# A change to a kernel

A Trainium2 kernel in Tile. Each change is traced through the code before it is run; then its result is given, and at the end why.

## The inputs

From the reference program:

~~~python
D_MODEL = 1024
BATCH = 1
SEQ = 256
DEPTH = 1
N_HEADS_A = 8
HEAD_DIM = 64
N_KV_GROUPS = 2
Q_PER_GROUP = N_HEADS_A // N_KV_GROUPS
D_ATTN = N_HEADS_A * HEAD_DIM
D_KV = N_KV_GROUPS * HEAD_DIM
CMP_BLOCK = 32
CMP_STRIDE = 16
CMP_HIDDEN = 256
SLC_BLOCK = 64
N_SELECT = 16
N_LOCAL = 2
WINDOW = 512
Q_CHUNK = 128
ATTN_SCALE = HEAD_DIM ** -0.5
NEG = -1e30
FORCE_SCORE = 1e4
D_RNN = D_MODEL
N_RNN_BLOCKS = 16
RNN_BLOCK = D_RNN // N_RNN_BLOCKS
CONV_WIDTH = 4
LRU_C = 8.0
D_FF = 4 * D_MODEL
EPS = 1e-6
IN_SIZES = (D_ATTN, D_KV, D_KV, D_KV, D_KV, D_KV, D_KV, N_HEADS_A * 3, D_RNN, D_RNN, D_MODEL, D_MODEL)
IN_SPLITS = tuple(int(v) for v in np.cumsum(IN_SIZES)[:-1])
D_IN = int(sum(IN_SIZES))
NA_HEADS = 8
NB_HEADS = 8
NB_KV_HEADS = 2
GRID_W = 64
NA_KH_MAX = 8
NA_KW = 16
WIN = 128
BLOCK = 128
ROPE_THETA = 10000.0
D_FF_2 = 2816
WIDTH_A = NA_HEADS * HEAD_DIM
WIDTH_BQ = NB_HEADS * HEAD_DIM
WIDTH_BKV = NB_KV_HEADS * HEAD_DIM
_drawn_inputs = setup_inputs
def setup_inputs(seed=0):
    out = dict(first_inputs(seed))
    for name, value in second_inputs(seed + 1).items():
        if name != "x":
            out[name + "_2"] = value
    return out
def setup_inputs(seed=0):
    import zlib
    import numpy as np
    out = dict(_drawn_inputs(seed))
    spreads = {}
    factors = {'norm1_w': 6.506,
     'cmp_pos_k': 8.0,
     'cmp_pos_v': 3.28,
     'conv_b': 3.733,
     'lru_b_a': 8.0,
     'lru_b_i': 8.0,
     'norm2_w': 2.992,
     'ffn1_norm_2': 6.591,
     'mix_norm_2': 8.0,
     'na_rpb_2': 6.469,
     'sink_logit_2': 8.0,
     'ffn2_norm_2': 7.382,
     'final_norm_2': 2.737}
    for name, (base, spread) in spreads.items():
        noise = np.random.default_rng([zlib.crc32(name.encode()), seed]).standard_normal(out[name].shape)
        drawn = base * np.exp(spread * noise) if base else spread * noise
        out[name] = __import__('jax').numpy.asarray(drawn.astype(out[name].dtype))
    for name, factor in factors.items():
        out[name] = (out[name] * factor).astype(out[name].dtype)
    return out
~~~

## The kernel

This version passes the check below. Parts that the changes do not touch are left out, as marked.

~~~python
import numpy as np
import concourse.bacc as bacc
import concourse.bass as bass
import concourse.tile as tile
from concourse import mybir
from concourse.bass_utils import run_bass_kernel_spmd
F32 = mybir.dt.float32
F32R = mybir.dt.float32r
AF = mybir.ActivationFunctionType
ALU = mybir.AluOpType
AX = mybir.AxisListType
P = 128
T = 256
D = 1024
KD = D // P
DFF1 = 4096
DFF2 = 2816
# ... lines 18 to 25 stand in the diff
        self.pieces = []
        self.loc = {}
        self.fresh = True
    def add(self, key, name, rows, cols):
        w = sum(n for _, n in cols)
        room = PIECE if len(self.pieces) > EARLY else PIECE // 2
        if self.fresh or not self.pieces or self.pieces[-1][0] + w > room:
            self.pieces.append([0, []])
            self.fresh = False
        p = self.pieces[-1]
        self.loc[key] = (len(self.pieces) - 1, p[0], w)
        p[1].append((name, rows, cols))
        p[0] += w
    def close(self):
        self.fresh = True
    def chunks(self):
        out, i, n = [], 0, len(self.pieces)
        while i < n:
            c = 1 if i < SINGLE else 2
# ... lines 45 to 58 left out
def _constants():
    p = np.arange(P)
    out = {}
    out["ident"] = np.eye(P)
# ... lines 63 to 111 left out
        parts.append(np.asarray(a[n][0]).reshape(16, P).T)
    w2k = np.asarray(a["cmp_k_w2"][0])
    w2v = np.asarray(a["cmp_v_w2"][0])
    for h in range(2):
        parts += [w2k[h * P:(h + 1) * P], w2k[h * P:(h + 1) * P]]
    for h in range(2):
        parts.append(w2v[h * P:(h + 1) * P])
    return first, np.ascontiguousarray(np.concatenate(parts, 1))
NVEC = 14 * 8
NVEC2 = 32 + 256 + 128
CONST = _constants()
CONST_1 = ("causal", "cmp_add", "cmp_ok", "kcmask", "vcmask", "sum2")
# ... lines 124 to 134 stand in the diff
    def buf(self, k):
        while len(self.bufs) <= k // 4:
            self.bufs.append(self.big(f"{self.name}_{len(self.bufs)}", F32R, (P, 2, 4, T)))
        return self.bufs[k // 4]
    def both(self, k):
        return self.buf(k)[:, :, k % 4, :]
    def tile(self, k):
        return [self.buf(k)[:, a, k % 4, :] for a in range(2)]
    def pair(self, p):
        q = 2 * p % 4
        return [self.buf(2 * p)[:, a, q:q + 2, :] for a in range(2)]
class Prog:
    def __init__(self, nc, tc, ctx_pools, d, dbg=None):
# ... lines 148 to 151 left out
        self.groups = []
        self.n_wide = 0
    def step(self, fn, blocks=()):
        for key, name, rows, cols in blocks:
            self.plan.add(key, name, rows, cols)
        self.steps.append((fn, [b[0] for b in blocks]))
    def prepare(self):
# ... lines 159 to 162 left out
        for ci, ch in enumerate(self.chunks):
# ... lines 164 to 167 left out
            for i in ch:
                self.chunk_of[i] = (ci, x)
# ... lines 170 to 173 left out
        self.n_dma = 0
        self.n_split = 0
        self.hi_ins = []
        self.lo_ins = []
        self.x_ins = []
        self.raw_ins = []
    def load_to(self, c):
        while self.n_dma <= min(c, len(self.chunks) - 1):
            ci = self.n_dma
            o, w = self.off[ci]
            if ci >= SINGLE or ci % (4 if ci < EARLY else 2) == 0:
                pool = "big" if ci < SINGLE else "raw"
# ... lines 186 to 194 stand in the diff
    def split_to(self, i):
        nc = self.nc
        while self.n_split <= min(i, len(self.plan.pieces) - 1):
            p = self.n_split
            ci, x = self.chunk_of[p]
            self.load_to(max(ci + 2, SINGLE))
            w = self.plan.pieces[p][0]
            src = self.raw[ci][:, x:x + w]
            hi = self.pools["whi"].tile([P, PIECE], F32R, tag="whi", name=f"whi{p}")
# ... lines 204 to 214 stand in the diff
            self.n_split += 1
    def wt(self, key):
        p, o, w = self.plan.loc[key]
        self.split_to(p + 2)
        hi, lo = self.split[p]
        return hi[:, o:o + w], lo[:, o:o + w]
    def behind(self, ins, before):
        self.tc.add_manual_dep(ins.ins, before.ins.name, mybir.DependencyInfo(mybir.DependencyClass.NoSync, mybir.DependencyReason.DATA),
                               reason="order")
        return ins
    def table(self, group, **kw):
        ins = self.nc.scalar.activation(**kw)
        if not self.groups or self.groups[-1][0] != group:
            self.groups.append((group, []))
        if len(self.groups) > 1:
            for before in self.groups[-2][1]:
# ... lines 231 to 236 stand in the diff
        return self.pools["big"].tile(list(shape), dt, tag="big", name=name)
    def tmp(self, name, dt=F32, n=512, tag="tmp"):
        return self.pools["tmp"].tile([P, n], dt, tag=tag, name=name)
    def small(self, shape, name, dt=F32):
        return self.pools["sm"].tile(list(shape), dt, tag="sm" + str(int(np.prod(shape[1:]))), name=name)
    def mm3(self, out, wh, wl, xh, xl, start, stop):
        mm = self.nc.tensor.matmul
        for r, (a, b) in enumerate(((xh, wh), (xh, wl), (xl, wh))):
            mm(out, a, b, start=start and r == 0, stop=stop and r == 2, skip_group_check=True)
# ... lines 246 to 252 stand in the diff
        mm(bank[:, :T], wl, x[:, 0, :], start=False, stop=stop, skip_group_check=True)
    def banks(self, name):
        out = []
        for nn in range(2):
            tag = WIDE[self.n_wide % len(WIDE)]
            self.n_wide += 1
            out.append(self.ps(tag, f"{name}_{nn}"))
        return out
    def fold(self, out, bs):
        for nn, b in enumerate(bs):
            o = out[:, nn * T:(nn + 1) * T]
            self.nc.scalar.activation(out=o, in_=b[:, T:], func=AF.Copy)
            self.nc.vector.tensor_tensor(out=o, in0=b[:, :T], in1=o, op=ALU.add)
    def split2(self, hi, lo, src, scale=1.0):
        nc = self.nc
        if isinstance(scale, float) and scale == 1.0:
            nc.scalar.activation(out=hi, in_=src, func=AF.Copy)
            nc.vector.tensor_tensor(out=lo, in0=src, in1=hi.bitcast(F32), op=ALU.subtract)
        else:
            nc.scalar.activation(out=hi, in_=src, func=AF.Copy, scale=scale)
            nc.vector.scalar_tensor_tensor(out=lo, in0=src, scalar=scale, in1=hi.bitcast(F32), op0=ALU.mult, op1=ALU.subtract)
    def fm(self, tag, name, nk, npair, x, evac, rows=None, cols=None, lead=2, hold=2, after=None):
# ... lines 275 to 277 left out
        def part(p, k0, k1):
            blocks = [((tag, k, n), name, rows(k), cols(n)) for k in range(k0, k1) for n in (2 * p, 2 * p + 1)]
            def fn():
                if k0 == 0:
                    st[p] = self.banks(f"{tag}_{p}")
                for k in range(k0, k1):
                    for nn in range(2):
                        wh, wl = self.wt((tag, k, 2 * p + nn))
                        self.mm_wide(st[p][nn], wh, wl, x(k), k == 0, k == nk - 1)
# ... lines 287 to 306 left out
def build(nc, tc, d, out, es, dbg=None):
    pools = {}
    def pool(name, bufs, space=None):
        kw = {"space": space} if space is not None else {}
        pools[name] = es.enter_context(tc.tile_pool(name=name, bufs=bufs, **kw))
# ... lines 312 to 326 left out
    G = Prog(nc, tc, pools, d, dbg)
    one = pools["one"]
    V = {}
    S = {}
    def keep(name, shape, dt=F32):
        t = one.tile(list(shape), dt, tag=name, name=name)
        S[name] = t
# ... lines 334 to 337 left out
    def constants(key, names):
        n = sum(CONST[k].shape[1] for k in names)
        t = one.tile([P, n], F32, tag="cst", name=key)
        o = 0
        for k in names:
            w = CONST[k].shape[1]
            S[k] = t[:, o:o + w]
            o += w
        return nc.sync.dma_start(out=t, in_=d[key])
    def both(name, shape, n=None):
        t = G.big(name, F32R, (P, 2) + tuple(shape))
        return t[:, 0], t[:, 1]
    def setup():
        hot = G.tmp("hot")
        nc.vector.memset(hot, 1.0)
        hb = G.ps("t", "hot")
        for n in (512, 384):
            nc.tensor.matmul(hb[:, :n], hot[:, :P], hot[:, :n], start=True, stop=True)
        warm = G.small((P, 1), "warm")
        nc.vector.memset(warm, 1.0)
        nc.scalar.activation(out=warm, in_=warm, func=AF.Sigmoid)
# ... lines 359 to 364 stand in the diff
        nc.sync.dma_start(out=vec, in_=d["vec"])
        for k in range(8):
            nc.sync.dma_start(out=res[:, k:k + 1, :], in_=d["x"][:, k:k + 1, :])
            G.load_to(k)
        vec2 = keep("vec2", (P, NVEC2))
        o = 0
        for k in _VEC:
            V[k] = vec[:, o:o + 8]
            o += 8
        V["pos"] = vec2[:, 0:32].rearrange("p (k j) -> p k j", k=2)
        V["w2k"] = vec2[:, 32:288].rearrange("p (h c) -> p h c", h=2)
        V["w2v"] = vec2[:, 288:416].rearrange("p (h c) -> p h c", h=2)
        S["u0"] = Parts(G.big, "u0")
        for k in range(8):
            h, l = S["u0"].tile(k)
            w = V["norm1"][:, k:k + 1]
            if k:
                hi = nc.scalar.activation(out=h, in_=res[:, k, :], func=AF.Copy, scale=w)
# ... lines 383 to 385 left out
            G.x_ins.append((hi, lo))
    def rstd_of(ss, name, n=2, add=EPS):
        v = G.small((P, n), "v_" + name)
        nc.vector.tensor_scalar(out=v, in0=ss, scalar1=1.0 / D, scalar2=add, op0=ALU.mult, op1=ALU.add)
        r = G.small((P, n), "rs_" + name)
        S["pow"] = nc.gpsimd.tensor_tensor(out=r, in0=v, in1=S["mhalf"][:, :n], op=ALU.pow)
        return r
    def sumsq_acc(key, p, src, scale=None):
        if p == 0:
            S[key] = pools["half"].tile([P, 512], F32, tag="half", name=key)
            dst = S[key]
        else:
            dst = G.tmp(f"{key}_{p}")
        if scale is None:
            nc.scalar.activation(out=dst, in_=src, func=AF.Square)
        else:
            for k in range(2):
                nc.scalar.activation(out=dst[:, k * T:(k + 1) * T], in_=src[:, k * T:(k + 1) * T], func=AF.Square,
                                     scale=scale[:, k:k + 1])
        if p:
            nc.vector.tensor_tensor(out=S[key], in0=S[key], in1=dst, op=ALU.add)
    def sumsq_cols(keys):
# ... lines 408 to 421 stand in the diff
    def two(rb):
        return rb[:, None, :].to_broadcast([P, 2, T])
    def pair(t, p):
        return t[:, 2 * p:2 * p + 2, :]
    def v2(b):
        return b.rearrange("p (k t) -> p k t", k=2)
    def norm_in(key, wkey, acc):
        def nxt(p):
            if p == 0:
                S[key] = Parts(G.big, key)
            for k in (2 * p, 2 * p + 1):
                G.split2(*S[key].tile(k), S["res"][:, k, :], V[wkey][:, k:k + 1])
            sumsq_acc(acc, p, pair(S["res"], p).rearrange("p k t -> p (k t)"))
        return nxt
    def norm_fin(acc, name, copy=False):
        with tc.high_priority():
            v = sumsq_cols([acc])[:, 0, :, 0]
            if copy:
                ss = G.small((P, 2), "ssc" + name)
                nc.vector.tensor_copy(ss, v)
                v = ss
            r = rstd_of(v, name)
            norm_row(r, name)
    def norm_row(r, name):
        S["col" + name] = r
        S["rb" + name] = bcast(r, name)
    G.step(setup)
    xu = lambda k: S["u0"].both(k)
    def norm0():
        G.behind(nc.sync.dma_start(out=keep("ident", (P, P)), in_=d["ident"]), G.raw_ins[9])
        for p in range(4):
            if p == 0:
# ... lines 454 to 463 stand in the diff
        nc.vector.tensor_tensor(out=v2(kv), in0=v2(b), in1=two(S["rbA"]), op=ALU.mult)
        S["cmpA"] = G.big("cmpA", shape=(P, 4, 512))
        src = S["cmpA"][:, 0:2, :].rearrange("p g (k t) -> p g k t", k=2)
        S["cmp_src"] = src
        kv3 = kv.rearrange("p (k t) -> p k t", k=2)
        for g in range(2):
            nc.gpsimd.dma_start(out=src[0:64, g], in_=kv3[64 * g:64 * g + 64])
            S["kv_ins"] = nc.gpsimd.dma_start(out=src[64:128, g, :, 0:T - 1], in_=kv3[64 * g:64 * g + 64, :, 1:T])
    HALF = (slice(0, 64), slice(64, 128))
    def put_q(q, t):
        for s in range(2):
            own, other = HALF[s], HALF[1 - s]
# ... lines 476 to 484 left out
    def ev_q(p, b):
        if p == 0:
            S["q"] = G.big("q_1", F32R, (P, 2, 4, T))
        t = G.tmp(f"q{p}")
        nc.vector.scalar_tensor_tensor(out=v2(t), in0=v2(b), scalar=-0.125, in1=two(S["rbA"]), op0=ALU.mult, op1=ALU.mult)
        put_q(lambda s: S["q"][:, s, 2 * p:2 * p + 2, :], v2(t))
    def ev_k(p, b):
        t = G.big("k_1", F32R, (P, 2048))
        S["kh"] = t[:, 0:1024].rearrange("p (s b t) -> p s b t", s=2, b=2)
        S["kl"] = t[:, 1024:2048].rearrange("p (s b t) -> p s b t", s=2, b=2)
        t = G.tmp("k_sb")
        nc.vector.tensor_tensor(out=v2(t), in0=v2(b), in1=two(S["rbA"]), op=ALU.mult)
# ... lines 497 to 504 stand in the diff
        S["vh"], S["vl"] = (t[:, 768 * a:768 * a + 768].rearrange("p (i b c) -> p i b c", i=2, b=2) for a in range(2))
        for v in (S["vh"], S["vl"]):
            nc.gpsimd.memset(v[:, :, :, 64:128].bitcast(F32), 0.0)
        gts = keep("gates", (P, 2, 24))
        hc = G.small((P, 2), "halfcol")
        nc.vector.tensor_scalar(out=hc, in0=S["colA"], scalar1=0.5, scalar2=None, op0=ALU.mult)
        banks = [G.ps("g", f"vg{i}") for i in range(2)]
        for k in range(8):
            wh, wl = G.wt(("vg", k))
            xh, xl = S["u0"].tile(k)
            for i in range(2):
                sl = slice(i * P, (i + 1) * P)
                G.mm3(banks[i][:, :280], wh, wl, xh[:, sl], xl[:, sl], k == 0, k == 7)
        for i in range(2):
            for br in range(2):
                h, l = (S[key][:, i, br].rearrange("p (u c) -> p u c", u=3)[:, 0:3:2, :] for key in ("vh", "vl"))
                src = banks[i][:, br * P:(br + 1) * P].rearrange("p (g c) -> p g c", g=2)
                G.split2(h, l, src, S["colA"][:, i:i + 1])
            nc.scalar.activation(out=gts[:, i, :], in_=banks[i][:, 256:280], func=AF.Tanh, scale=hc[:, i:i + 1])
        nc.vector.tensor_scalar(out=gts, in0=gts, scalar1=1.0, scalar2=0.5, op0=ALU.add, op1=ALU.mult)
# ... lines 525 to 534 left out
    def cmp_x():
        t = G.big("cmpB", F32R, (P, 2, 16, 64))
        S["cxs"] = t
        for kv in range(2):
# ... lines 539 to 544 left out
            pos = V["pos"][:, kv, None, :, None].to_broadcast([P, 2, 16, 1])
            G.split2(h[:, :, :, 15:16], l[:, :, :, 15:16], pos)
    def cmp_w1(q):
        kv, j0 = q // 4, 4 * (q % 4)
        def fn():
# ... lines 550 to 552 left out
            for j in range(j0, j0 + 4):
                w = G.wt(("cw1", kv, j))
                for r in range(2):
                    nc.tensor.matmul(b[:64, :], S["cxs"][:, kv, j, :], w[r], start=j == 0 and r == 0, stop=j == 15 and r == 1,
                                     skip_group_check=True)
# ... lines 558 to 561 left out
        G.step(fn, [(("cw1", kv, j), ("cmp_k_w1", "cmp_v_w1")[kv], [(j * P, P)], [(0, T)]) for j in range(j0, j0 + 4)])
    def cmp_hT():
# ... lines 564 to 574 left out
        for g in range(2):
            nc.vector.tensor_tensor(out=h3[:, :, g, 0:15], in0=h3[:, :, g, 0:15], in1=pos.to_broadcast([P, 4, 15]), op=ALU.add)
    def cmp_fin():
# ... lines 578 to 580 left out
        nc.vector.scalar_tensor_tensor(out=u, in0=u, scalar=1.0, in1=hid, op0=ALU.add, op1=ALU.mult)
        nc.scalar.activation(out=u, in_=u, func=AF.Tanh, scale=float(np.sqrt(2.0 / np.pi)))
        nc.vector.scalar_tensor_tensor(out=hid, in0=u, scalar=1.0, in1=hid, op0=ALU.add, op1=ALU.mult)
    def cmp_w2():
        hid = S["cmp_hid"]
        rep = G.tmp("cmp_rep")[:, :256].rearrange("p (h r c) -> p h r c", h=2, r=4)
        nc.vector.tensor_copy(rep, hid[:, 1, :, None, :].to_broadcast([P, 2, 4, 32]))
# ... lines 588 to 590 left out
        for ht in range(2):
            nc.tensor.matmul(b[:, 64:128], rep[:, ht].rearrange("p r c -> p (r c)"), V["w2v"][:, ht, :],
                             start=ht == 0, stop=ht == 1, skip_group_check=True)
        kc = b[:, 0:32].rearrange("p (s n) -> p s n", s=2)
        kl = G.small((P, 32), "kcl").rearrange("p (s n) -> p s n", s=2)
# ... lines 596 to 598 left out
        nc.vector.tensor_tensor(out=vc.rearrange("p (s c) -> p s c", s=8), in0=b[:, None, 64:128].to_broadcast([P, 8, 64]),
                                in1=S["vcmask"][:, :, None].to_broadcast([P, 8, 64]), op=ALU.mult)
# ... lines 601 to 607 left out
    def cmp_attn():
        b = G.ps("s", "cmps")
        for i in range(2):
            for j in range(4):
                for s in range(2):
                    o = i * 256 + j * 64 + s * 32
                    nc.tensor.matmul(b[:, o:o + 32], S["q"][:, s, j, i * P:(i + 1) * P], S["kc"][:, s, :], start=True, stop=True,
                                     skip_group_check=True)
        t = G.tmp("cmpt", n=256)
        b3 = b.rearrange("p (a u n) -> p a u n", u=2, n=16)
        nc.vector.tensor_tensor(out=t.rearrange("p (a n) -> p a n", n=16), in0=b3[:, :, 0, :],
                                in1=S["cmp_add"].rearrange("p (a n) -> p a n", n=16), op=ALU.add)
        nc.vector.tensor_tensor(out=t.rearrange("p (a n) -> p a n", n=16), in0=t.rearrange("p (a n) -> p a n", n=16),
                                in1=b3[:, :, 1, :], op=ALU.add)
        t3 = t.rearrange("p (a n) -> p a n", n=16)
        mx = G.small((P, 16), "cmpm")
        nc.vector.tensor_reduce(out=mx, in_=t3, axis=AX.X, op=ALU.min)
        nc.vector.tensor_tensor(out=t3, in0=t3, in1=mx[:, :, None].to_broadcast([P, 16, 16]), op=ALU.subtract)
        G.table("exp", out=t, in_=t, func=AF.Exp, scale=-1.0)
        nc.vector.tensor_tensor(out=t, in0=t, in1=S["cmp_ok"], op=ALU.mult)
        sm = G.small((P, 16), "cmpsum")
        nc.vector.tensor_reduce(out=sm, in_=t3, axis=AX.X, op=ALU.add)
        nc.vector.tensor_scalar(out=sm, in0=sm, scalar1=1e-20, scalar2=None, op0=ALU.max)
        rc = G.small((P, 16), "cmprc")
        nc.vector.reciprocal(rc, sm)
        f = G.small((P, 16), "cmpf")
# ... lines 634 to 637 left out
        nc.vector.tensor_tensor(out=t3, in0=t3, in1=f[:, :, None].to_broadcast([P, 16, 16]), op=ALU.mult)
        pt = G.ps("t", "cmppt")
        for i in range(2):
            nc.tensor.transpose(pt[:, i * P:(i + 1) * P], t[:, i * P:(i + 1) * P], S["ident"])
        G.split2(S["pch"], S["pcl"], pt[:, :T])
    def scores2(name, q, kh, kl):
        bs = [G.ps("s", f"S{name}{s}") for s in range(2)]
        for s in range(2):
            for i in range(2):
                o = slice(i * T, i * T + T)
                nc.tensor.matmul(bs[s][:, o], q(s, i), kh(s), start=True, stop=False, skip_group_check=True)
                nc.tensor.matmul(bs[s][:, o], q(s, i), kl(s), start=False, stop=True, skip_group_check=True)
        return bs
    def softmax(name, segs, post):
        n = len(segs)
        nm = G.small((P, n), "nm" + name)
        for c, (t, b, mask, on_act) in enumerate(segs):
            nc.vector.tensor_tensor_reduce(out=t, in0=b, in1=mask, scale=1.0, scalar=3e38, op0=ALU.add, op1=ALU.min,
                                           accum_out=nm[:, c:c + 1])
        fin = post(nm)
        sm = G.small((P, n), "sm" + name)
        for c, (t, b, mask, on_act) in enumerate(segs):
            G.table("exp", out=t, in_=t, func=AF.Exp, scale=-1.0, bias=nm[:, c:c + 1], accum_out=sm[:, c:c + 1])
        f = fin(sm)
        for c, (t, b, mask, on_act) in enumerate(segs):
            if on_act:
                nc.scalar.activation(out=t, in_=t, func=AF.Copy, scale=f[:, c:c + 1])
            else:
                nc.vector.tensor_scalar(out=t, in0=t, scalar1=f[:, c:c + 1], scalar2=None, op0=ALU.mult)
    def probs_T(name, tiles, dst):
        for s in range(2):
            pt = G.ps("t", f"pt{name}{s}")
            ts = tiles(s)
            for e, t in enumerate(ts):
                nc.tensor.transpose(pt[:, e * P:(e + 1) * P], t, S["ident"])
# ... lines 673 to 677 left out
    def nsa_scores(u, j):
# ... lines 679 to 686 left out
        for s in range(2):
            for o, i, keys in parts:
                nc.tensor.matmul(o(s), qs(s, i), keys(kh[:, s]), start=True, stop=False, skip_group_check=True)
                nc.tensor.matmul(o(s), qs(s, i), keys(kl[:, s]), start=False, stop=True, skip_group_check=True)
# ... lines 691 to 700 left out
        def fin(sm):
            f = G.small((P, 2 * n), "f" + nm_)
# ... lines 703 to 708 left out
    def nsa_T(br, j):
# ... lines 710 to 712 left out
        else:
            w = S[f"at1{j}"]
# ... lines 715 to 719 left out
    def nsa_pv(br, p):
# ... lines 721 to 724 left out
        for kb in range(2):
            for s in range(2):
                for a, x in TERMS:
                    pt = S["pt", br][s][x].rearrange("p (j t) -> p j t", j=2)
                    nc.tensor.matmul(o[:, :, P:] if kb else o, vs[a][:, kb, br, 64 * s:64 * s + 128], pt[:, :, T:] if kb else pt[:, :, :T],
                                     start=br + kb + s + a + x == 0, stop=br + kb + s == 3 and x == 1, skip_group_check=True)
    def nsa_cmp_pv(j):
        o = S["o1"][:, (j % 2) * T:(j % 2) * T + T]
        for a, x in ((S["vch"], S["pch"]), (S["vcl"], S["pch"]), (S["vch"], S["pcl"])):
            nc.tensor.matmul(o, a[:, j * P:(j + 1) * P], x, start=False, stop=False, skip_group_check=True)
    def nsa_out(p):
        G.split2(*(pair(S["q"][:, a], p) for a in range(2)), v2(S["o1"]))
    def rnn_prep():
        pr = keep("rp", (P, 4, 8))
        cc, ta, tb, tc_ = (pr[:, i, :] for i in range(4))
        G.behind(nc.gpsimd.tensor_scalar(out=ta, in0=V["lam"], scalar1=-1.0, scalar2=None, op0=ALU.mult), S["pow"])
        nc.vector.tensor_tensor(out=tb, in0=ta, in1=V["lam"], op=ALU.min)
        G.table("sigmoid", out=tc_, in_=tb, func=AF.Sigmoid, scale=-1.0)
        G.table("sigmoid", out=tb, in_=tb, func=AF.Sigmoid)
        nc.vector.reciprocal(tc_, tc_)
        nc.gpsimd.tensor_tensor(out=tb, in0=tb, in1=tc_, op=ALU.mult)
        w = G.small((P, 8), "sp_w")
        z = G.small((P, 8), "sp_z")
        z2 = G.small((P, 8), "sp_z2")
        nc.gpsimd.tensor_scalar(out=w, in0=tb, scalar1=2.0, scalar2=None, op0=ALU.add)
# ... lines 750 to 753 left out
        for k in (17, 15, 13, 11, 9, 7, 5, 3, 1):
            nc.gpsimd.tensor_scalar(out=w, in0=w, scalar1=1.0 / k, scalar2=None, op0=ALU.add)
# ... lines 756 to 758 left out
        nc.gpsimd.tensor_tensor(out=cc, in0=w, in1=ta, op=ALU.add)
        S["cc"] = cc
    def ev_xr(p, b):
# ... lines 762 to 764 left out
        t2 = G.tmp(f"xr{p}")
        nc.vector.tensor_tensor(out=v2(t2), in0=v2(b), in1=two(S["rbA"]), op=ALU.mult)
        x2 = v2(t2)
        for tt in range(2):
            t = 2 * p + tt
            nc.scalar.activation(out=xc[:, t, :], in_=x2[:, tt, :], func=AF.Identity, scale=V["conv3"][:, t:t + 1],
                                 bias=V["conv_b"][:, t:t + 1])
            for s in range(1, 4):
                nc.vector.scalar_tensor_tensor(out=xc[:, t, s:], in0=x2[:, tt, :T - s], scalar=V[f"conv{3 - s}"][:, t:t + 1],
                                               in1=xc[:, t, s:], op0=ALU.mult, op1=ALU.add)
# ... lines 775 to 777 left out
    def lru(p):
        def fn():
            if p == 0:
                S["ra"], S["rt"] = G.big("ra"), G.big("rt")
            for t in (2 * p, 2 * p + 1):
                b = G.ps("s", f"lru{t}")
                for m in range(2):
                    wh, wl = G.wt(("lru", t, m))
                    G.mmx(b[:, m * T:(m + 1) * T], wh, wl, S["xcp"].both(t), m == 0, True)
                G.table("sigmoid", out=S["ra"][:, t, :], in_=b[:, :T], func=AF.Sigmoid, bias=V["b_a"][:, t:t + 1])
                ig = G.tmp(f"ig{t}")
                G.table("sigmoid", out=ig[:, :T], in_=b[:, T:], func=AF.Sigmoid, bias=V["b_i"][:, t:t + 1])
                nc.scalar.activation(out=S["rt"][:, t, :], in_=S["ra"][:, t, :], func=AF.Tanh, scale=S["cc"][:, t:t + 1])
# ... lines 791 to 797 left out
    def rnn_exp():
        for p in range(4):
            for t in (2 * p, 2 * p + 1):
                G.table("exp", out=S["ra"][:, t, :], in_=S["ra"][:, t, :], func=AF.Exp, scale=S["cc"][:, t:t + 1])
            sq = G.tmp(f"asq{p}")
            nc.scalar.activation(out=v2(sq), in_=pair(S["ra"], p), func=AF.Square)
            nc.vector.scalar_tensor_tensor(out=pair(S["rt"], p), in0=v2(sq), scalar=1.0, in1=pair(S["rt"], p), op0=ALU.add,
                                           op1=ALU.mult)
    def rnn_sqrt():
        for h in range(2):
            sl = slice(4 * h, 4 * h + 4)
            G.table("sqrt", out=S["rt"][:, sl, :], in_=S["rt"][:, sl, :], func=AF.Sqrt, scale=-1.0)
# ... lines 810 to 812 left out
    def rnn_gelu():
        for h in range(2):
            sl = slice(4 * h, 4 * h + 4)
            G.table("gelu", out=S["rg"][:, sl, :], in_=S["rg"][:, sl, :], func=AF.Gelu_apprx_tanh)
    def rnn_scan(p):
        sl = slice(2 * p, 2 * p + 2)
        if p == 0:
            S["rnn"] = Parts(G.big, "rnn")
        for t in (2 * p, 2 * p + 1):
            nc.vector.tensor_tensor_scan(S["xc"][:, t, :], S["ra"][:, t, :], S["xc"][:, t, :], 0.0, ALU.mult, ALU.add)
        nc.vector.tensor_tensor(out=S["rg"][:, sl, :], in0=S["xc"][:, sl, :], in1=S["rg"][:, sl, :], op=ALU.mult)
        G.split2(*S["rnn"].pair(p), S["rg"][:, sl, :])
    def ev_tanh(key):
        def ev(p, b):
            if p == 0:
# ... lines 828 to 834 stand in the diff
        queue.append(("s", 0, j_))
        if j_:
            queue.append(("t", 1, j_ - 1))
        queue += [("s", 1, j_), ("t", 0, j_)]
    queue.append(("t", 1, 3))
    values = [(br, j) for j in (1, 3) for br in range(2)]
    def take():
        kind, br, j = queue.pop(0)
        G.step(lambda: (nsa_scores if kind == "s" else nsa_T)(br, j))
    def take_values():
        br, j = values.pop(0)
        if br:
            G.step(lambda: [nsa_cmp_pv(e) for e in (j - 1, j)])
        G.step(lambda: nsa_pv(br, j // 2))
        if br:
            G.step(lambda: nsa_out(j // 2))
    def fm1(tag, cols, p, ev, pool="g"):
        if isinstance(cols, int):
            c0 = cols
            cols = lambda n: [(c0 + n * P, P)]
        def fn():
            b = G.ps(pool, f"{tag}{p}")
# ... lines 857 to 863 stand in the diff
        rows = (("kcvc", lambda n: [((512, 640)[n], P)]), ("q", lambda n: [(n * 64, 64), (256 + n * 64, 64)]))
        def fn():
            S["kcvc"], S["q0"] = G.ps("g", "kcvc0"), G.ps("s", "q0")
            for k in range(8):
                ws = [(S[key][:, nn * T:(nn + 1) * T], *G.wt((tag, k, nn)), nn) for key, tag in (("kcvc", "kcvc"), ("q0", "q"))
                      for nn in range(2)]
                x = xu(k)
                for o, wh, wl, nn in ws:
                    for a in range(2):
                        nc.tensor.matmul(o, wh, x[:, a, :], start=k + nn + a == 0, stop=False, skip_group_check=True)
                for o, wh, wl, nn in ws:
                    nc.tensor.matmul(o, wl, x[:, 0, :], start=False, stop=k == 7, skip_group_check=True)
        G.step(fn, [((tag, k, n), W1, [(k * P, P)], cols(n)) for k in range(8) for tag, cols in rows for n in range(2)])
# ... lines 877 to 881 left out
    def merge(tag, wa, wb, ka, kb, xa, xb, rows_a, rows_b):
        done = []
        def mm(p, sfx, nk, x, key):
            b = G.ps("g", f"{tag}{sfx}{p}")
            for k in range(nk):
                for nn in range(2):
                    wh, wl = G.wt((tag + sfx, k, 2 * p + nn))
                    G.mmx(b[:, nn * T:(nn + 1) * T], wh, wl, x(k), k == 0 and nn == 0, k == nk - 1)
            t = pair(S[key], p)
            nc.vector.scalar_tensor_tensor(out=t, in0=t, scalar=1.0, in1=v2(b), op0=ALU.add, op1=ALU.mult)
        def fin(p):
# ... lines 893 to 895 left out
            nc.vector.tensor_tensor(out=t, in0=t, in1=pair(S["tgb"], p), op=ALU.add)
            G.split2(*S[tag].pair(p), t)
        def branch(p, sfx):
            w, nk, x, rows = ((wa, ka, xa, rows_a), (wb, kb, xb, rows_b))[sfx == "b"]
            G.step(lambda: mm(p, sfx, nk, x, "tg" + sfx),
# ... lines 901 to 907 left out
    PARTS_1 = {
        "pv": lambda n: take_values(), "q": lambda p: fm1("q", lambda n: [(n * 64, 64), (256 + n * 64, 64)], p, ev_q, "s"),
        "k": lambda p: fm1("k", lambda n: [((768, 1024)[n], P)], 0, ev_k), "vg": lambda p: vg_step(),
        "xr": lambda p: fm1("xr", 1304, p, ev_xr), "ga": lambda p: fm1("ga", 3352, p, ga), "gr": lambda p: fm1("gr", 2328, p, ev_gr),
        "gb": lambda p: fm1("gb", 4376, p, gb), "cw": cmp_w1, "lru": lru, "scan": lambda p: G.step(lambda: rnn_scan(p)),
        "ma": lambda p: m1(p, "a"), "mb": lambda p: m1(p, "b"), "at": lambda n: [take() for _ in range(n)]}
    STEPS_1 = {"q_fin": lambda: ev_q(0, S["q0"]), "norm": norm0, "kv_fin": kcvc_fin, "cst": set_consts, "prep": rnn_prep, "cmp_x": cmp_x, "cmp_hT": cmp_hT, "cmp_fin": cmp_fin, "cmp_w2": cmp_w2, "cmp_attn": cmp_attn,
               "exp": rnn_exp, "sqrt": rnn_sqrt, "bt": rnn_bt, "gelu": rnn_gelu}
    first()
    for w in ORDER_1.split():
# ... lines 918 to 921 left out
    def add_res(p, bs, fac):
        for nn, b in enumerate(bs):
            r = S["res"][:, 2 * p + nn, :]
            for a in range(2):
                nc.vector.scalar_tensor_tensor(out=r, in0=b[:, a * T:(a + 1) * T], scalar=fac, in1=r, op0=ALU.mult, op1=ALU.add)
# ... lines 927 to 931 left out
    def xof(key):
        return lambda k: S[key].both(k)
    out_proj("wo", "w_out", xof("m1"), 0.5, norm_in("u1", "norm2", "acc1"))
# ... lines 935 to 942 left out
    def fm_norm(tag, name, npair, x, evac, fin):
        st = {}
        def part(p, k0, k1, post=None):
            blocks = [((tag, k, n), name, [(k * P, P)], [(n * P, P)]) for k in range(k0, k1) for n in (2 * p, 2 * p + 1)]
            def fn():
                if k0 == 0:
                    st[p] = G.banks(f"{tag}_{p}")
                for k in range(k0, k1):
                    for nn in range(2):
                        wh, wl = G.wt((tag, k, 2 * p + nn))
                        G.mm_wide(st[p][nn], wh, wl, x(k), k == 0, k == 7)
# ... lines 954 to 964 left out
    fm_norm("w1", "mlp_w1", 16, xof("u1"), ev_mlp, lambda: norm_fin("acc1", "A", True))
    def ev_mlp2(p, bs):
# ... lines 967 to 975 left out
        sumsq_acc("acc1", p, flat)
        sumsq_acc("acc2", p, flat, V["final"][:, 2 * p:2 * p + 2])
    G.fm("w2", "mlp_w2", 32, 4, xof("hid"), ev_mlp2, lead=0)
    def norm_fin2():
        ss = G.small((P, 4), "ss2")
        nc.vector.tensor_copy(ss.rearrange("p (a i) -> p a i", a=2), sumsq_cols(["acc1", "acc2"])[:, :, :, 0])
        r3 = rstd_of(ss[:, 0:2], "f3")
        m = G.small((P, 2), "m2")
# ... lines 984 to 992 left out
    def ffn(tag, wg, wu, x, fin):
        st = {}
        def part(p, k0, k1, side, post=None):
            name = (wg, wu)[side]
            blocks = [((tag, side, k, n), name, [(k * P, P)], [(n * P, P)]) for k in range(k0, k1)
                      for n in (2 * p, 2 * p + 1)]
            def fn():
                if k0 == 0:
                    st[p, side] = G.banks(f"{tag}{side}_{p}")
                for k in range(k0, k1):
                    for nn in range(2):
                        wh, wl = G.wt((tag, side, k, 2 * p + nn))
                        G.mm_wide(st[p, side][nn], wh, wl, x(k), k == 0, k == 7)
# ... lines 1006 to 1034 left out
    nin = norm_in("u3", "mix", "acc1")
# ... lines 1036 to 1041 left out
    def bias_load():
# ... lines 1043 to 1053 left out
        G.behind(nc.gpsimd.dma_start(out=sk, in_=d["rows"][0, 0:8].partition_broadcast(P)), S["kv_ins"])
    def bias_mask():
        S["nab"] = []
        for hh, raw in enumerate(S["nar"]):
            nb = G.big(f"nab{hh}", shape=(P, 4, 6, 64))
            S["nab"].append(nb)
            nc.vector.tensor_tensor(out=nb.rearrange("p h e j -> p (h e) j"), in0=S["nacol"][:, None, :].to_broadcast([P, 24, 64]),
                                    in1=raw[:, :, ::-1], op=ALU.subtract)
    def mix_fin():
        norm_fin("acc1", "A")
# ... lines 1064 to 1080 left out
    def rope_tile(name, b, scale):
        t = G.tmp("rt" + name)[:, :T]
        nc.scalar.activation(out=t, in_=b, func=AF.Copy, scale=scale)
# ... lines 1084 to 1088 left out
        nc.vector.tensor_tensor(out=t, in0=t, in1=u, op=ALU.add)
# ... lines 1090 to 1096 left out
    def z2(tag, c, p, ev, cols=None, ks=(0, 8), post=None, pool="g"):
        cols = cols or (lambda n: [(c + n * P, P)])
        k0, k1 = ks
        def fn():
            if k0 == 0:
                S[tag, p] = G.ps(pool, f"{tag}{p}")
            b = S[tag, p]
            for k in range(k0, k1):
                for nn in range(2):
                    wh, wl = G.wt((tag, k, 2 * p + nn))
                    G.mmx(b[:, nn * T:(nn + 1) * T], wh, wl, x3(k), k == 0 and nn == 0, k == 7)
# ... lines 1108 to 1111 left out
        G.step(fn, [((tag, k, n), W2, [(k * P, P)], cols(n)) for k in range(k0, k1) for n in (2 * p, 2 * p + 1)])
    def va():
# ... lines 1114 to 1121 left out
        for k in range(8):
            xh, xl = S["u3"].tile(k)
            for c in range(2):
                wh, wl = G.wt(("va", k, c))
                for i in range(2):
                    sl = slice(i * P, (i + 1) * P)
                    G.mm3(banks[i][c][:, :320], wh, wl, xh[:, sl], xl[:, sl], k == 0, k == 7)
        for i in range(2):
            col = S["colA"][:, i:i + 1]
            b0, b1 = (banks[i][c][:, :320].rearrange("p (h c) -> p h c", c=64) for c in range(2))
            for u, j0, nh, src in ((0, 0, 3, b0[:, 0:5:2]), (1, 0, 2, b0[:, 1:5:2]), (1, 2, 2, b1[:, 0:3:2]), (0, 3, 1, b1[:, 1:2])):
                h, l = (S[key][:, i, j0:j0 + nh, 128 * u:128 * u + 64] for key in ("vah", "val"))
                G.split2(h, l, src, col)
            h, l = (S[key][:, i].rearrange("p (u c) -> p u c", u=3)[:, 0:3:2, :] for key in ("vbh", "vbl"))
            G.split2(h, l, b1[:, 3:5], col)
    def kb():
        bk = G.ps("g", "kb")
        for k in range(8):
            wh, wl = G.wt(("kb", k))
            G.mmx(bk[:, :T], wh, wl, x3(k), k == 0, k == 7)
# ... lines 1142 to 1147 left out
    def na_scores(j):
# ... lines 1149 to 1153 left out
        def post(nm):
            def fin(sm):
                f = G.small((P, 4), "f" + nm_)
# ... lines 1157 to 1160 left out
    def gq_scores(j):
        nm_ = f"b{j}"
        bs = scores2(nm_, lambda s, i: S["qb"][:, s, j, i * P:(i + 1) * P], lambda s: S["kbh"][:, s, :], lambda s: S["kbl"][:, s, :])
        sk = S["sink"].rearrange("p (s j) -> p s j", s=2)[:, :, j:j + 1].to_broadcast([P, 2, 2])
        def post(nm):
            m3 = nm.rearrange("p (s i) -> p s i", s=2)
            nc.vector.scalar_tensor_tensor(out=m3, in0=sk, scalar=-1.0, in1=m3, op0=ALU.mult, op1=ALU.min)
            es = G.small((P, 4), "es" + nm_)
            nc.vector.tensor_tensor(out=es.rearrange("p (s i) -> p s i", s=2), in0=m3, in1=sk, op=ALU.add)
            nc.scalar.activation(out=es, in_=es, func=AF.Exp)
            def fin(sm):
                nc.vector.tensor_tensor(out=es, in0=es, in1=sm, op=ALU.add)
                f = G.small((P, 4), "f" + nm_)
# ... lines 1174 to 1182 left out
    def b2_values(kind, j):
# ... lines 1184 to 1188 left out
        for kb in range(2):
            for s in range(2):
                for a, x in TERMS:
                    v = (S["vah"], S["val"])[a][:, kb, j] if kind == "a" else (S["vbh"], S["vbl"])[a][:, kb]
                    nc.tensor.matmul(o, v[:, 64 * s:64 * s + 128], pts[s][x][:, kb * T:(kb + 1) * T], start=kb + s + a + x == 0,
                                     stop=kb + s == 2 and x == 1, skip_group_check=True)
# ... lines 1195 to 1198 left out
    def ev_g2(key):
        def ev(p, b):
            if p == 0:
                S[key] = G.big(key + "2")
            t = pair(S[key], p)
            nc.vector.scalar_tensor_tensor(out=t, in0=v2(b), scalar=0.5, in1=two(S["rbA"]), op0=ALU.mult, op1=ALU.mult)
            nc.scalar.activation(out=t, in_=t, func=AF.Tanh)
# ... lines 1206 to 1216 left out
    PARTS_2 = {
# ... lines 1218 to 1220 left out
        "ga": lambda p: z2("ga2", 2304, p, g2a), "gb": lambda p: z2("gb2", 3328, p, g2b),
# ... lines 1222 to 1226 left out
    G.step(lambda: constants("cst2", CONST_2))
# ... lines 1228 to 1233 left out
    out_proj("wo2", "w_out_2", xof("m2"), 0.5, norm_in("u4", "ffn2", "acc1"))
    def to_tok():
# ... lines 1236 to 1240 left out
        for i in range(2):
            for hh in range(2):
                b = G.ps("t", f"htok{i}{hh}")
                for k in range(4):
                    nc.tensor.transpose(b[:, k * P:(k + 1) * P], S["res"][:, 4 * hh + k, i * P:(i + 1) * P], S["ident"])
                nc.scalar.activation(out=ht[:, i, hh * 512:(hh + 1) * 512], in_=b, func=AF.Copy)
    ffn("f2", "ffn2_w_gate_2", "ffn2_w_up_2", xof("u4"), lambda: norm_fin("acc1", "A"))
    G.step(to_tok)
    fs = {}
    def last(hh, k0, k1):
        c0 = hh * 512
        end = k1 == 22
        def fn():
            if hh == 0 and k0 == 0:
                fs["ss"] = G.small((P, 6), "ssf")
            if k0 == 0:
                fs[hh] = [G.ps("g", f"ld{hh}{i}") for i in range(2)]
            ws = {k: G.wt(("ld", hh, k)) for k in range(k0, k1)} if end else None
            for k, i in ([(k, i) for i in range(2) for k in range(k0, k1)] if end else [(k, i) for k in range(k0, k1) for i in range(2)]):
                wh, wl = ws[k] if end else G.wt(("ld", hh, k))
                sl = slice(i * P, (i + 1) * P)
                xh, xl = S["hid"].tile(k)
                G.mm3(fs[hh][i], wh, wl, xh[:, sl], xl[:, sl], k == 0, k == 21)
                if k == 21:
                    added(hh, i)
        G.step(fn, [(("ld", hh, k), "ffn2_w_down_2", [(k * P, P)], [(c0, 512)]) for k in range(k0, k1)])
    def added(hh, i):
# ... lines 1268 to 1271 left out
        for sl in half if hh else (slice(0, 512),):
            nc.vector.scalar_tensor_tensor(out=y[:, sl], in0=fs[hh][i][:, sl], scalar=0.5, in1=y[:, sl], op0=ALU.mult, op1=ALU.add)
        if hh == 0:
            nc.scalar.activation(out=t, in_=y, func=AF.Square, scale=1.0 / 32.0, accum_out=ss[:, 0:1])
            nc.vector.tensor_scalar(out=ss[:, 0:1], in0=ss[:, 0:1], scalar1=EPS, scalar2=None, op0=ALU.add)
# ... lines 1277 to 1279 left out
        nc.scalar.activation(out=t[:, a], in_=y[:, a], func=AF.Square, scale=1.0 / 32.0, accum_out=ss[:, 1:2])
        nc.vector.tensor_tensor_reduce(out=t[:, b], in0=y[:, b], in1=y[:, b], scale=1.0 / D, scalar=0.0, op0=ALU.mult, op1=ALU.add,
                                       accum_out=ss[:, 2:3])
        e, r = G.small((P, 1), f"sse{i}"), G.small((P, 1), f"rs_last{i}")
        nc.vector.tensor_tensor(out=e, in0=ss[:, 0:1], in1=ss[:, 1:2], op=ALU.add)
        nc.vector.tensor_tensor(out=e, in0=e, in1=ss[:, 2:3], op=ALU.add)
        nc.gpsimd.tensor_tensor(out=r, in0=e, in1=S["mhalf"][:, 0:1], op=ALU.pow)
        z = S["htok"][:, i, 0:512]
        nc.scalar.activation(out=z, in_=z, func=AF.Copy, scale=r)
# ... lines 1289 to 1292 left out
    for hh in range(2):
        for k0, k1 in ((0, 2), (2, 6), (6, 10), (10, 14), (14, 18), (18, 22)):
            last(hh, k0, k1)
    return G, S
def run_steps(G, dump=None):
# ... lines 1298 to 1302 left out
def program(dbg=None):
# ... lines 1304 to 1307 left out
    d = {"x": dram("in_x_dram", (P, KD, T)), "vec": dram("in_vec_dram", (P, NVEC)), "vec2": dram("in_vec2_dram", (P, NVEC2)), "ident": dram("in_ident_dram", (P, P)),
         "cst1": dram("in_cst1_dram", _group(CONST_1).shape), "cst2": dram("in_cst2_dram", _group(CONST_2).shape),
# ... lines 1310 to 1318 left out
def host_arrays(a, plan):
# ... lines 1320 to 1330 left out
    vec, vec2 = _vectors(a)
    xT = np.asarray(a["x"])[0].T.reshape(KD, P, T).transpose(1, 0, 2)
    return {"in_x_dram": np.ascontiguousarray(xT), "in_vec_dram": vec, "in_vec2_dram": vec2,
            "in_ident_dram": CONST["ident"], "in_cst1_dram": _group(CONST_1), "in_cst2_dram": _group(CONST_2),
# ... lines 1335 to 1339 left out
~~~

## The check

Each version is built for the chip and then run in the instruction-level simulator with its race detector on. The run must end, and the outputs must be finite and agree with the reference within bounds. A version can fail by a data race, a semaphore race, a deadlock, NaN or inf, wrong values, a read of memory that it has not written, or a refusal by the build. The simulator fills memory that was never written with NaN and refuses most reads of bytes that still belong to an earlier tile. Tile gives a tile its slot at its first write; tiles of one tag take their slots in the order in which the code first writes them, while other ready work may be reordered; a deadlock over slots is found when the kernel is built.

## Change 1, to the kernel above

~~~diff
--- before.py
+++ after.py
@@ -18,8 +18,9 @@
 EPS = 1e-6
 LOW = -float(2.0 ** 100)
 PIECE = 1024
-EARLY = 8
-SINGLE = 12
+TIED = 8
+EARLY = 12
+SINGLE = 14
 WIDE = ("g", "g", "g", "s", "s", "o")
 class Plan:
     def __init__(self):
@@ -124,11 +125,12 @@
 CONST_2 = ("band", "nacol", "cos", "sin", "rot")
 def _group(names):
     return np.ascontiguousarray(np.concatenate([CONST[n] for n in names], 1))
-ORDER_1 = """norm cst xr0 kv_fin q_fin k0 q1 cmp_x ga0 cw0 vg0 cw1 xr1 cw2 at1 ga1 cw3 prep cw4 xr2 cw5 at1 ga2 cw6 cw7 gr0 cmp_hT cmp_fin
-cmp_w2 xr3 cmp_attn at2 ga3 at1 lru0 lru1 gr1 lru2 lru3 at1 gr2 at1 gr3 pv0 at1 exp sqrt bt at1 gelu gb0 pv0 at1 scan0 at1
+ORDER_1 = """norm cst xr0 kv_fin q_fin k0 q1 cmp_x ga0 cw0 vg0 cw1 xr1 cw2 at1 ga1 cw3 prep cw4 xr2 cw5 at1 ga2 cw6 cw7 xr3 cmp_hT cmp_fin
+cmp_w2 gr0 cmp_attn at2 lru0 lru1 ga3 at1 lru2 lru3 gr1 at1 gr2 pv0 at1 gr3 exp sqrt bt at1 gelu gb0 pv0 at1 scan0 at1
 scan1 gb1 gb2 scan2 at2 scan3 gb3 at1 mb0 at1 mb1 pv0 at1 mb2 pv0 mb3 ma0 ma1 ma2 ma3"""
 ORDER_2 = """qs0 qs1 qe0 qe1 nb ka0 ka1 va at1 qb0 at1 qb1 at2 kb at3 ga0 at3 ga1 at3 ga2 at3 ga3 at3 gb0 at2 gb1 at2 gb2 at1
 ma0 gb3 ma1 mb0 ma2 mb1 ma3 mb2 mb3"""
+NORM_AT = (3, 6)
 class Parts:
     def __init__(self, big, name):
         self.big, self.name, self.bufs = big, name, []
@@ -186,9 +188,9 @@
                 t = self.pools[pool].tile([P, 2 * PIECE], F32, tag=pool, name=f"raw{ci}")
             else:
                 t = self.raw[ci - 1][:, PIECE // 2 if ci < EARLY else PIECE:]
-            queue = self.nc.sync if ci else self.nc.scalar
+            queue = self.nc.sync if ci > 2 else self.nc.scalar
             self.raw_ins.append(queue.dma_start(out=t[:, :w], in_=self.d["ws"][o:o + P * w].rearrange("(p w) -> p w", p=P)))
-            if ci > 1:
+            if ci not in (0, 3):
                 self.behind(*self.raw_ins[:-3:-1])
             self.raw[ci] = t
             self.n_dma += 1
@@ -204,11 +206,11 @@
             lo = self.pools["wlo"].tile([P, PIECE], F32R, tag="wlo", name=f"wlo{p}")
             self.hi_ins.append(nc.scalar.activation(out=hi[:, :w], in_=src, func=AF.Copy))
             self.lo_ins.append(nc.vector.tensor_tensor(out=lo[:, :w], in0=src, in1=hi[:, :w].bitcast(F32), op=ALU.subtract))
-            if p < EARLY:
+            if p < TIED:
                 if p:
                     self.behind(self.hi_ins[p], self.x_ins[p][0])
                 self.behind(self.lo_ins[p], self.x_ins[p][1])
-                if p + 1 < EARLY:
+                if p + 1 < TIED:
                     self.behind(self.x_ins[p + 1][0], self.hi_ins[p])
                     self.behind(self.x_ins[p + 1][1], self.lo_ins[p])
             self.split[p] = (hi, lo)
@@ -231,6 +233,9 @@
                 self.behind(ins, before)
         self.groups[-1][1].append(ins)
         return ins
+    def tanh(self, **kw):
+        have = self.groups[-1][0] if self.groups else "sqrt"
+        return self.table("exp" if have == "sqrt" else have, **kw)
     def ps(self, tag, name):
         return self.pools[tag].tile([P, 512], F32, tag=tag, name=name)
     def big(self, name, dt=F32, shape=(P, 8, T)):
@@ -246,7 +251,8 @@
     def mmx(self, out, wh, wl, x, start, stop):
         mm = self.nc.tensor.matmul
         for r, (a, b) in enumerate(((wh, x[:, 0, :]), (wh, x[:, 1, :]), (wl, x[:, 0, :]))):
-            mm(out, a, b, start=start and r == 0, stop=stop and r == 2, skip_group_check=True)
+            ins = mm(out, a, b, start=start and r == 0, stop=stop and r == 2, skip_group_check=True)
+        return ins
     def mm_wide(self, bank, wh, wl, x, start, stop):
         mm = self.nc.tensor.matmul
         mm(bank.rearrange("p (a t) -> p a t", a=2), wh, x, start=start, stop=False, skip_group_check=True)
@@ -359,6 +365,7 @@
         ones = keep("ones", (P, 2))
         nc.vector.memset(ones, 1.0)
         nc.vector.memset(keep("mhalf", (P, 2)), -0.5)
+        nc.gpsimd.tensor_tensor(out=G.small((P, 2), "warm_p"), in0=ones, in1=S["mhalf"], op=ALU.pow)
         res = G.big("res")
         S["res"] = res
         vec = keep("vec", (P, NVEC))
@@ -408,14 +415,14 @@
         b = G.ps("t", "ssq_" + keys[0])
         v = b[:, :len(keys) * 4].rearrange("p (a i c) -> p a i c", a=len(keys), i=2)
         for a, key in enumerate(keys):
-            nc.vector.tensor_tensor(out=S[key][:, :T], in0=S[key][:, :T], in1=S[key][:, T:], op=ALU.add)
+            S["fold_ins"] = nc.vector.tensor_tensor(out=S[key][:, :T], in0=S[key][:, :T], in1=S[key][:, T:], op=ALU.add)
             for i in range(2):
-                nc.tensor.matmul(v[:, a, i, :], S[key][:, i * P:(i + 1) * P], S["ones"], start=True, stop=True)
+                S["ssq_ins", i] = nc.tensor.matmul(v[:, a, i, :], S[key][:, i * P:(i + 1) * P], S["ones"], start=True, stop=True)
         return v
     def bcast(col, name):
         b = G.ps("t", "bc_" + name)
         for i in range(2):
-            nc.tensor.transpose(b[:, i * P:(i + 1) * P], col[:, i:i + 1].to_broadcast([P, P]), S["ident"])
+            S["bc_ins", i] = nc.tensor.transpose(b[:, i * P:(i + 1) * P], col[:, i:i + 1].to_broadcast([P, P]), S["ident"])
         r = one.tile([P, T], F32, tag="rb_" + name[:1], name="rb_" + name)
         nc.scalar.activation(out=r, in_=b[:, :T], func=AF.Copy)
         return r
@@ -454,10 +461,15 @@
                 S["acc1"] = pools["half"].tile([P, 512], F32, tag="half", name="acc1")
             sq = G.tmp(f"sq{p}") if p else S["acc1"]
             ins = nc.scalar.activation(out=v2(sq), in_=pair(S["res"], p), func=AF.Square)
-            G.behind(ins, G.hi_ins[8])
+            G.behind(ins, (G.x_ins[7][0], G.x_ins[7][0], G.hi_ins[7], G.hi_ins[8])[p])
             if p:
-                nc.vector.tensor_tensor(out=S["acc1"], in0=S["acc1"], in1=sq, op=ALU.add)
+                G.behind(G.hi_ins[6 + p], ins)
+                add = nc.vector.tensor_tensor(out=S["acc1"], in0=S["acc1"], in1=sq, op=ALU.add)
+                G.behind(add, (G.x_ins[7][1], G.lo_ins[7], G.lo_ins[8])[p - 1])
+                if p < 3:
+                    G.behind(G.lo_ins[6 + p], add)
         norm_fin("acc1", "A")
+        G.behind(G.lo_ins[9], S["fold_ins"])
     def kcvc_fin():
         b = S["kcvc"]
         kv = G.tmp("kv_sb")
@@ -497,8 +509,8 @@
         put_k(lambda s: S["kh"][:, s], lambda s: S["kl"][:, s], v2(t))
     W1 = "w_in"
     def set_consts():
-        G.behind(nc.sync.dma_start(out=S["vec2"], in_=d["vec2"]), G.raw_ins[11])
-        G.behind(constants("cst1", CONST_1), G.raw_ins[11])
+        G.behind(nc.sync.dma_start(out=S["vec2"], in_=d["vec2"]), G.raw_ins[13])
+        G.behind(constants("cst1", CONST_1), G.raw_ins[13])
     def vg():
         t = G.big("v_1", F32R, (P, 2048))
         S["kc"] = t[:, 1536:1600].rearrange("p (s c) -> p s c", s=2)
@@ -828,7 +840,7 @@
                 S[key] = G.big(key)
             t = pair(S[key], p)
             nc.vector.tensor_tensor(out=t, in0=v2(b), in1=two(S["rbA"]), op=ALU.mult)
-            nc.scalar.activation(out=t, in_=t, func=AF.Tanh, scale=0.5)
+            G.tanh(out=t, in_=t, func=AF.Tanh, scale=0.5)
         return ev
     queue = []
     for j_ in range(4):
@@ -857,7 +869,10 @@
             for k in range(8):
                 for nn in range(2):
                     wh, wl = G.wt((tag, k, 2 * p + nn))
-                    G.mmx(b[:, nn * T:(nn + 1) * T], wh, wl, xu(k), k == 0 and nn == 0, k == 7)
+                    ins = G.mmx(b[:, nn * T:(nn + 1) * T], wh, wl, xu(k), k == 0 and nn == 0, k == 7)
+                if tag == "xr" and p == 0 and k in NORM_AT:
+                    for i in range(2):
+                        G.behind(S[("ssq_ins", "bc_ins")[NORM_AT.index(k)], i], ins)
             ev(p, b)
         G.step(fn, [((tag, k, n), W1, [(k * P, P)], cols(n)) for k in range(8) for n in (2 * p, 2 * p + 1)])
     def first():
~~~

### Trace

Step 1. The hunks in order.
- Constants: TIED 8 is new, EARLY goes 8→12, SINGLE 12→14. EARLY and SINGLE govern piece widths and raw chunks in "big".
- ORDER_1 is reordered: gr0/xr3 swap, the lru and ga3 steps move, and the `atN` and `pv0` words around gr1..gr3 move. NORM_AT is new.
- load_to: chunks 0 to 2 go on the scalar queue; the chain is cut at 3.
- split_to: the tie to x_ins uses TIED.
- tanh() puts the gate tanh in a table group; mmx returns its last matmul.
- setup: a gpsimd pow into a small tile "warm_p".
- sumsq_cols and bcast record fold_ins, ssq_ins and bc_ins.
- norm0: new order edges among Square, add, hi_ins and lo_ins.
- set_consts: behind raw_ins[13].
- ev_tanh calls G.tanh; fm1 places ssq and bc behind xr0's matmuls at k=3 and k=6.

Step 2. Pieces. `room = PIECE if len(self.pieces) > EARLY else PIECE // 2` now makes pieces 0 to 11 512 wide. first() has 4 blocks of 128 per k, so pieces 0 to 7 hold k=0..7. xr0 has 16 blocks, 2048 columns: pieces 8 (k 0,1), 9 (k 2,3), 10 (k 4,5) and 11 (k 6,7). Chunks 0, 4, 8 and 12 start a "big" tile of 2048. Chunk 11 ends at 4·512 = 2048, and 12 and 13 take 1024 each. Before, the starts were 0, 4, 8 and 10: four tiles too. The space is the same and no index leaves the tile.

Step 3. DMA order. `if ci not in (0, 3)` with `self.raw_ins[:-3:-1]` gives (last, previous). Chunks 1 and 2 follow 0 on scalar, 3 starts sync, and 4 follows 3. Data still waits on Tile's own semaphores, since these edges only order. load_to(max(ci+2, 14)) at the first split fills raw_ins through 14, so raw_ins[9] and raw_ins[13] exist when named.

Step 4. Can the norm0 edges form a cycle? first() calls wt for piece 7, hence split_to(9), so hi_ins and lo_ins 0 to 9 exist. The scalar chain is x7 → sq1 → hi7 → sq2 → hi8 → sq3 → hi9. The vector chain is x7 → add1 → lo7 → add2 → lo8 → add3 → fold → lo9. The tie in split_to puts hi7 behind x7 and x7 behind hi6, the same direction. Squares read only `res`, so nothing leads back. Closed.

ssq behind xr0 k=3: that matmul needs piece 9, so lo9, which waits on fold and not on ssq. bc waits on k=6, which needs piece 11 and not bc. xr0's bank is the second "g" tile after kcvc0; its matmuls need no rbA, only ev does. vg holds two "g" tiles at once, so two slots exist. The key expression yields ("ssq_ins", i) and ("bc_ins", i), both set in the norm step before xr0. No cycle shows.

Step 6. warm_p: `in0=ones, in1=S["mhalf"]` are both memset on the lines above. The operands are SBUF, legal for GpSimd, and pow on it is already used by rstd_of. The output is never read.

Step 7. tanh groups. With no group yet, ga0 gets "exp"; ga3 after lru1 gets "sigmoid"; gb0 after gelu gets "gelu". Each edge points from later code to earlier code, so these edges alone form no cycle. The Trainium skill's ScalarE page says a pass of the compiler's back end places a table load before each activation that needs one, so values do not hinge on the grouping.

Step 8. ORDER_1 data. lru0 reads xcp for t=0,1, from xr0; lru1..3 need xr1..3, all earlier. gr0..gr3 precede gelu. ga3 precedes ma3. Those hold.

Step 9. Do the `at` words still feed `pv`? The queue built in code, by number: 1 s00, 2 s10, 3 t00, 4 s01, 5 t10, 6 s11, 7 t01, 8 s02, 9 t11, 10 s12, 11 t02, 12 s03, 13 t12, 14 s13, 15 t03, 16 t13 (kind, br, j). values is (0,1), (1,1), (0,3), (1,3).
Old order before the first pv0: at1, at1, at2, at1 (ga3), at1 (lru3), at1 (gr2) = 7 takes, ending exactly at t01. Second pv0: 7 + 1 + 1 = 9, exactly t11. Third: 9 + 1 + 1 + 2 + 1 + 1 = 15, exactly t03. Fourth: 16, exactly t13.
New order: line one, at1 and at1 = 2; `cmp_attn at2` = 4; `ga3 at1` = 5; `gr1 at1` = 6; then `gr2 pv0`. Only six takes precede the first pv0, so t01 is not taken. `gr2 at1 gr3 pv0 at1` became `gr2 pv0 at1 gr3`: one `at1` was lost. The other pv0s come after 8, 14 and 15 takes, each one short, and the total is 15 of 16.

Step 10. What the first pv0 reads. take_values pops (0, 1) and registers `nsa_pv(br, j // 2)`, that is nsa_pv(0, 0). It does `pt = S["pt", br][s][x].rearrange("p (j t) -> p j t", j=2)` and feeds `pt[:, :, :T]` and `pt[:, :, T:]`: both j halves. nsa_T(0, 0) has run and can fill j=0; nsa_T(0, 1), which fills j=1, is the seventh take and comes after. Tile orders by program order, so the later write cannot precede this read; it becomes a write after the read.

Step 11. Could something else have filled the j=1 half? The body of nsa_T where the tile is made (lines 715 to 719) and the parsing loop's tail (918 to 921) are left out. The printed producer of "pt" is the nsa_T step per (br, j); no printed line clears it, and br=0, j=1 is the first pair, so no earlier group's data sits in that tile. The matmuls read bytes with no writer yet, or bytes left by an earlier tile. The other groups repeat it: t11, t03 and t13 are each missing at their pv0, and t13 never runs in the printed words.

Step 12. Weighing. The schedule edges, chunk layout, added GpSimd instruction and table groups hold on the printed lines. The lost `at1` is certain on every schedule, since it is a program-order fault that Tile's dependencies preserve. The forecast is a refused or NaN read at the first nsa_pv, of the half of the probability tile for j=1. NaN at the output would be a consequence, met later; a build complaint is possible only through unseen lines.

Verdict before the run: it reads memory that it has not written, or goes out of bounds (chance of passing: 4 in 100).

### Result

The version read memory that it had not written, or went out of bounds.

~~~text
RuntimeError: Attempt to read data for sbuf tensor pt000h_1393 (id: 178) accessed memory that's partially uninitialized
~~~

## Trying a fix

Steps 9 and 10 found it: the unwritten part of pt000h is likely the j=1 half of the tile for br 0, j 0, s 0. The missing word belongs before the first `pv0`; after `gr2`, where the old order had it, it restores counts 7, 9, 15 and 16.

~~~diff
--- before.py
+++ after.py
@@ -127,5 +127,5 @@
     return np.ascontiguousarray(np.concatenate([CONST[n] for n in names], 1))
 ORDER_1 = """norm cst xr0 kv_fin q_fin k0 q1 cmp_x ga0 cw0 vg0 cw1 xr1 cw2 at1 ga1 cw3 prep cw4 xr2 cw5 at1 ga2 cw6 cw7 xr3 cmp_hT cmp_fin
-cmp_w2 gr0 cmp_attn at2 lru0 lru1 ga3 at1 lru2 lru3 gr1 at1 gr2 pv0 at1 gr3 exp sqrt bt at1 gelu gb0 pv0 at1 scan0 at1
+cmp_w2 gr0 cmp_attn at2 lru0 lru1 ga3 at1 lru2 lru3 gr1 at1 gr2 at1 pv0 at1 gr3 exp sqrt bt at1 gelu gb0 pv0 at1 scan0 at1
 scan1 gb1 gb2 scan2 at2 scan3 gb3 at1 mb0 at1 mb1 pv0 at1 mb2 pv0 mb3 ma0 ma1 ma2 ma3"""
 ORDER_2 = """qs0 qs1 qe0 qe1 nb ka0 ka1 va at1 qb0 at1 qb1 at2 kb at3 ga0 at3 ga1 at3 ga2 at3 ga3 at3 gb0 at2 gb1 at2 gb2 at1
~~~

With the seventh take before the first `pv0`, both halves of each probability tile are written before nsa_pv reads them, and all 16 queue entries run. The scores and transposes regain their old order against the value steps, so tile lifetimes there stay close to the passing version. No tile is added. What remains is a second fault hidden by the first, such as slot order after moving `gr0` or a cycle through the new order edges; the build already passed those edges. Chance of passing: 88 in 100.

The patched version passed the check.

The pass confirms that one more take before the first `pv0` supplies the bytes reported unwritten; the patched version was not run on a chip. The patch cures the fault and gives up no part of the change. "No tile is added" is loose against the failing version: its sixteenth entry, t13, never ran, and it likely brings PSUM tiles of its own, one per s, through `probs_T`. `at3` after `cmp_attn` would give the same counts.

## Why change 1 failed

The rule is from the code: `nsa_pv(br, p)` reads both j halves of `S["pt", br]`, so both `nsa_T` steps of the pair must come before its `pv0`. Nothing but the number of `at` takes in `ORDER_1` ties the two queues together; in the old order seven came before the first `pv0`, and that count protected the passing kernel.

A chip would be harmed as well (not run): by the code the matmuls would take whatever bytes the slot held in place of probabilities. Semaphores keep program order and cannot repair it.

The trace in hindsight. Steps 9 and 10 decided it, and their counts hold. "Printed producer" in step 11 says too much: the lines in which `nsa_T` writes `S["pt", br]` are left out, and it is the message and the one-word repair that bear it out. Step 11 left open whether the unseen part of `nsa_T` or the parsing loop could fill the j=1 half; the failing run and the pass after one added take speak against it. Its choice between bytes with no writer and another tile's bytes is settled as unwritten. The shortfalls at the later `pv0` words were not reached in the failing run; the patched version has none of them. That version keeps the order edges, chunk layout and table groups, and its pass supports steps 2 to 8 in the simulator, though no run tested those hunks alone.

To carry over. When a schedule string that pops from hidden queues is reordered, recount the producer pops before each consumer word against the queue position that the consumer needs; one lost `at1` shifts every later `pv0`.
